# A change to a kernel

A Trainium2 kernel in Tile. Each change is traced through the code before it is run; then its result is given, and at the end why.

## The inputs

From the reference program:

~~~python
D_MODEL = 2048
BATCH = 1
SEQ = 512
DEPTH = 1
CHUNK = 64
N_META = 16
SSM_WIDTH = D_MODEL // 2
SSM_GROUP = 16
SSM_GROUPS = SSM_WIDTH // SSM_GROUP
SSM_STATE = 64
SB_WIDTH = D_MODEL // 2
SB_HEADS = 8
SB_HEAD_DIM = SB_WIDTH // SB_HEADS
Q_BLOCK = 128
IN_WIDTH = 2 * SSM_WIDTH + 4 * SB_WIDTH
DEEPNORM_ALPHA = (2.0 * DEPTH) ** 0.25
DEEPNORM_BETA = (8.0 * DEPTH) ** -0.25
LN_EPS = 1e-5
DT_MIN = 1e-3
DT_MAX = 1e-1
kernel_name = "hybrid_s5_stickbreaking_gated_deepnorm"
~~~

The reference program's inputs, by name, type and shape:

~~~text
x: float32 [1, 512, 2048]
meta_tokens: float32 [16, 2048]
w_in: float32 [1, 2048, 6144]
ssm_lambda_re: float32 [1, 64, 64]
ssm_lambda_im: float32 [1, 64, 64]
ssm_log_dt: float32 [1, 64]
ssm_b_re: float32 [1, 64, 64, 16]
ssm_b_im: float32 [1, 64, 64, 16]
ssm_c_re: float32 [1, 64, 16, 64]
ssm_c_im: float32 [1, 64, 16, 64]
ssm_d: float32 [1, 64, 16]
w_glu: float32 [1, 1024, 2048]
b_glu: float32 [1, 2048]
w_branch_ssm: float32 [1, 1024, 2048]
w_branch_sb: float32 [1, 1024, 2048]
w_gate: float32 [1, 2048, 4096]
b_gate: float32 [1, 4096]
w_out: float32 [1, 2048, 2048]
ln_gain: float32 [1, 2048]
ln_bias: float32 [1, 2048]
~~~

## The kernel

This version passes the check below. Parts that the changes do not touch are left out, as marked.

~~~python
from contextlib import ExitStack
import concourse.bass as bass
import concourse.tile as tile
from concourse import mybir
from concourse._compat import with_exitstack
F32 = mybir.dt.float32
F32R = mybir.dt.float32r
BF16 = mybir.dt.bfloat16
I32 = mybir.dt.int32
ACTF = mybir.ActivationFunctionType
ALU = mybir.AluOpType
PSUM = bass.MemoryType.PSUM
DRAM = bass.MemoryType.DRAM
P = 128
D = 2048
KT = D // P
T = 8
NK = 66
MK = 2
L = T * NK
S = 512
SK = S // T
NM = T * MK
HALF = ((0, 272), (272, L))
LP = 576
NT = 8
NG = 8
HOLD = 7
ALPHA = 2.0 ** 0.25
EPS = 1e-5
RMAGIC = 12582912.0
PIO2 = (1.5703125, 0.000483512878417968750, 3.13855707645416259766e-07, 6.0771005065061922e-11)
@with_exitstack
def kernel_body(
    ctx: ExitStack,
    tc: tile.TileContext,
    xT: bass.AP,
    xr: bass.AP,
    wst: bass.AP,
    lam: bass.AP,
    ldt: bass.AP,
    brep: bass.AP,
# ... lines 43 to 52 left out
):
    nc = tc.nc
    V, A, PE, SP, G = nc.vector, nc.scalar, nc.tensor, nc.sync, nc.gpsimd
    def pool(name, bufs=1, space=None, side=None):
        kw = dict(name=name, bufs=bufs)
        if space is not None:
            kw["space"] = space
        else:
            kw["reuse_waits"] = "tile"
            if side is not None:
                kw["side"] = side
        st = ExitStack()
        p = st.enter_context(tc.tile_pool(**kw))
        return p, st
    dram = ctx.enter_context(tc.tile_pool(name="dram", bufs=1, space=DRAM))
    acc_p = ctx.enter_context(tc.tile_pool(name="acc", bufs=4, space=PSUM))
    aux_p = ctx.enter_context(tc.tile_pool(name="aux", bufs=2, space=PSUM))
    aux2_p = ctx.enter_context(tc.tile_pool(name="aux2", bufs=1, space=PSUM))
    const = ctx.enter_context(tc.tile_pool(name="const", bufs=1))
    top = ctx.enter_context(tc.tile_pool(name="top", bufs=1, side="right"))
    top.tile([P, 24], F32, name="toppad")
    raw_p = ctx.enter_context(tc.tile_pool(name="raw", bufs=3))
    hi_p = ctx.enter_context(tc.tile_pool(name="hi", bufs=3))
    lo_p = ctx.enter_context(tc.tile_pool(name="lo", bufs=3))
    NCH = wst.shape[0]
    use, at_, br_ = list(range(96)), 112, []
    for kind, _ in MIX_ORDER:
        n_ = 4 if kind == "g" else 2
        (use if kind == "g" else br_).extend(range(at_, at_ + n_))
        at_ += n_
    use += list(range(96, 112)) + br_ + list(range(at_, NCH))
    def tt(out, a, b, op, eng=V):
        eng.tensor_tensor(out, a, b, op)
    def split_lo(lo, src, hi):
        tt(lo, src, hi.bitcast(F32), ALU.subtract)
    def aux(two=False):
        if two:
            return aux2_p.tile([P, 1024], F32, name="aux2")
        return aux_p.tile([P, 512], F32, name="aux")
# ... lines 92 to 94 left out
    held = {}
    def load_upto(c):
        while issued[0] <= min(c, NCH - 1):
            t = raw_p.tile([P, 1024], F32, tag="raw", name="raw")
            SP.dma_start(out=t, in_=wst[use[issued[0]]])
            raws[issued[0]] = t
            issued[0] += 1
    def prep_upto(c):
        while prepped[0] <= min(c, NCH - 1):
            i = prepped[0]
            t = raws.pop(i)
            hp, lp = held.get(i, (hi_p, lo_p))
            h = hp.tile([P, 1024], F32R, tag="hi", name="whi")
            lo = lp.tile([P, 1024], F32R, tag="lo", name="wlo")
            A.copy(h, t)
            split_lo(lo, t, h)
            his[i], los[i] = h, lo
            prepped[0] += 1
    def mm3(o, ah, al, bh, bl, start, stop):
        PE.matmul(o, ah, bh, start=start, stop=False)
        PE.matmul(o, ah, bl, start=False, stop=False)
        PE.matmul(o, al, bh, start=False, stop=stop)
    jk = lambda ap, n: ap.rearrange("p (j k) -> p j k", k=n)
    nat = lambda ap: ap.rearrange("p (k j) -> p j k", j=T)
    ud = [dram.tile([P, L], F32, name=f"ud{i}") for i in range(NT)]
    zd = [dram.tile([P, S], F32, name=f"zd{i}") for i in range(NT)]
    gd = [dram.tile([P, S], F32, name=f"gd{i}") for i in range(NT)]
    od = [dram.tile([P, S], F32, name=f"od{i}") for i in range(NT)]
    gtd = [dram.tile([P, S], F32, name=f"gtd{i}") for i in range(2 * KT)]
    sd = [dram.tile([16, NG * 240], F32, name=f"sd{i}") for i in range(NT)]
    pvd = [dram.tile([T, 64, 64], F32, name=f"pvd{r}") for r in range(2)]
# ... lines 126 to 129 left out
    def run_fillers():
        while fillers and fillers[0][0] <= piece[0]:
            fillers.pop(0)[1]()
    def schedule(items):
        fillers.extend((piece[0] + p_, f) for p_, f in items)
        fillers.sort(key=lambda t: t[0])
    def slot(pieces, finish=None, chunks=1, ahead=2):
        c = ctr[0]
        prep_upto(c + chunks - 1 + ahead)
        while pend:
            pend.pop(0)()
        h = [his.pop(c + x) for x in range(chunks)]
        lo = [los.pop(c + x) for x in range(chunks)]
        if chunks == 1:
            h, lo = h[0], lo[0]
        for k, f in enumerate(pieces):
            if k == 5 and ahead:
                load_upto(c + chunks - 1 + ahead + 3)
            run_fillers()
            f(h, lo)
            piece[0] += 1
        ctr[0] += chunks
        if finish is not None:
            pend.append(finish)
    with tc.manual_schedule():
        xp, x_st = pool("x", side="left")
        xp.tile([P, 48], F32, name="xpad")
        Xh = xp.tile([P, KT, LP], F32R, name="Xh")
        Xl = xp.tile([P, KT, LP], F32R, name="Xl")
        cp, c_st = pool("ssmc", side="right")
        ma, ma_st = pool("mainA", side="right")
        tp, t_st = pool("tmp", side="right")
        lr = tp.tile([P, P], F32, name="lr")
        li = tp.tile([P, P], F32, name="li")
        dt = tp.tile([P, P], F32, name="dt")
        xts = {}
        def load_x(c, n):
            xt = tp.tile([P, 2, L], F32, tag="xt", bufs=4, name="xt")
            SP.dma_start(out=xt[:, 0:n, :], in_=xT[:, c:c + n, :])
            xts[c] = xt[:, 0:n, :], n
            for e in range(1, n):
                xts[c + e] = xt[:, e:e + 1, :], 0
        def split_x(c):
            x, n = xts[c]
            r = x[:, 0, :].rearrange("p (j k) -> p j k", k=NK)[:, :, MK:NK]
            h, lo = jk(Xh[:, c, NM:L], SK), jk(Xl[:, c, NM:L], SK)
            A.copy(h, r)
            if n:
                m = x.rearrange("p c (j k) -> p c j k", k=NK)[:, :, :, 0:MK]
                mh_, ml_ = (t[:, c:c + n, 0:NM].rearrange("p c (j k) -> p c j k", k=MK) for t in (Xh, Xl))
                A.copy(mh_, m)
            split_lo(lo, r, h)
            if n:
                split_lo(ml_, m, mh_)
        held[3] = (tp, tp)
        first, last_ = slice(0, 256), slice(256, 1024)
        def load_part(c, cs_):
            if c not in raws:
                raws[c] = raw_p.tile([P, 1024], F32, tag="raw", name="raw")
            SP.dma_start(out=raws[c][:, cs_], in_=wst[c][:, cs_])
        def prep_part(c, cs_):
            if c not in his:
                his[c] = hi_p.tile([P, 1024], F32R, tag="hi", name="whi")
                los[c] = lo_p.tile([P, 1024], F32R, tag="lo", name="wlo")
            A.copy(his[c][:, cs_], raws[c][:, cs_])
            split_lo(los[c][:, cs_], raws[c][:, cs_], his[c][:, cs_])
        load_x(0, 1)
        load_part(0, first)
# ... lines 198 to 202 left out
        load_x(4, 2)
        for t_, src in ((dt, ldt), (lr, lam[0]), (li, lam[1])):
            SP.dma_start(out=t_, in_=src)
        load_x(6, 2)
# ... lines 207 to 213 left out
        ident = const.tile([P, P], F32, name="ident")
        sgn2 = const.tile([P, 2], F32, name="sgn2")
        sgn, nsgn = sgn2[:, 0:1], sgn2[:, 1:2]
        bg = const.tile([P, 16], F32, name="bg")
        bga = const.tile([P, 32], F32, name="bga")
        masku = const.tile([P, P], F32, name="masku")
        maskl = const.tile([P, P], F32, name="maskl")
        def load_const():
            SP.dma_start(out=ident, in_=cid)
            SP.dma_start(out=sgn2, in_=csgn)
            SP.dma_start(out=bg, in_=bglu)
            SP.dma_start(out=bga, in_=bgate)
            SP.dma_start(out=masku, in_=cmask)
        one = const.tile([P, 1], F32, name="one")
        G.memset(one, 1.0)
        nt_ = [0]
        def tmp(e, tag="g"):
            nt_[0] += 1
            return tp.tile([P, P], F32, tag="ds" + tag, bufs=11 if tag == "v" else 6, name=f"ds{nt_[0]}")
        def ts(o, a, s1, s2, op0, op1, e=V):
            e.tensor_scalar(o, a, s1, s2, op0, op1)
        def stt(o, a, s, b, op0, op1, e=V):
            if e is V:
                e.scalar_tensor_tensor(o, a, s, b, op0, op1)
            else:
                t = tp.tile([P, P], F32, tag="sttg", bufs=2, name="sttg")
                e.tensor_single_scalar(t, a, s, op0)
                tt(o, t, b, op1, e)
        def vexp(o, x0, e, tag):
            x = tmp(e, tag)
            ts(x, x0, -200.0, 100.0, ALU.max, ALU.min, e)
            yield
            n = tmp(e, tag)
            ts(n, x, 1.4426950408889634, RMAGIC, ALU.mult, ALU.add, e)
            yield
            ts(n, n, -RMAGIC, 0.0, ALU.add, ALU.add, e)
            yield
            r = tmp(e, tag)
            stt(r, n, -0.693359375, x, ALU.mult, ALU.add, e)
            yield
            stt(r, n, 2.12194440e-4, r, ALU.mult, ALU.add, e)
            yield
            q = tmp(e, tag)
            ts(q, r, 1.0 / 5040, 0.0, ALU.mult, ALU.add, e)
            yield
            for k, c in enumerate((1.0 / 720, 1.0 / 120, 1.0 / 24, 1.0 / 6, 0.5, 1.0)):
                stt(q, q, c, r, ALU.add, ALU.mult, e)
                yield
            n1 = tmp(e, tag)
            ts(n1, n, -126.0, 127.0, ALU.max, ALU.min, e)
            yield
            n2 = tmp(e, tag)
            tt(n2, n, n1, ALU.subtract, e)
            yield
            ts(n2, n2, -126.0, 127.0, ALU.max, ALU.min, e)
            yield
            s1 = tp.tile([P, P], I32, tag="ib", bufs=4, name="s1")
            ts(s1, n1, 127.0, 8388608.0, ALU.add, ALU.mult, e)
            yield
            s2 = tp.tile([P, P], I32, tag="ib", bufs=4, name="s2")
            ts(s2, n2, 127.0, 8388608.0, ALU.add, ALU.mult, e)
            yield
            stt(q, q, 1.0, s1.bitcast(F32), ALU.add, ALU.mult, e)
            yield
            tt(o, q, s2.bitcast(F32), ALU.mult, e)
            yield
        def vsincos(so, co, th, e, tag):
            n = tmp(e, tag)
            ts(n, th, 0.6366197723675814, RMAGIC, ALU.mult, ALU.add, e)
            yield
            ts(n, n, -RMAGIC, 0.0, ALU.add, ALU.add, e)
# ... lines 285 to 307 left out
            c = tmp(e, tag)
            ts(c, z, 2.443315711809948e-5, -1.388731625493765e-3, ALU.mult, ALU.add, e)
            yield
            tt(s, s, z, ALU.mult, e)
# ... lines 312 to 321 left out
            yield
            ts(c, c, 1.0, 0.0, ALU.add, ALU.add, e)
            yield
            m = tmp(e, tag)
            ts(m, n, 0.25, RMAGIC, ALU.mult, ALU.add, e)
            yield
            ts(m, m, -RMAGIC, 0.0, ALU.add, ALU.add, e)
            yield
            stt(m, m, -4.0, n, ALU.mult, ALU.add, e)
# ... lines 331 to 337 left out
            al = tmp(e, tag)
            ts(al, m2, 4.0, 0.0, ALU.is_equal, ALU.add, e)
            yield
            stt(al, m2, 0.0, al, ALU.is_equal, ALU.subtract, e)
# ... lines 342 to 357 left out
        def cmul(orr, oi, ar, ai, br, bi, shape, e):
# ... lines 359 to 363 left out
            if e not in cmt:
                if e is G:
                    cmt[e] = [hs[:, 256 * (k % 2):256 * (k % 2 + 1)] for k in range(4)]
                else:
                    t = [tp.tile([P, 2, L], F32, tag="xt", bufs=4, name=f"cmv{k}") for k in range(2)]
# ... lines 369 to 379 left out
        def power_table(tr, ti, n, w, e):
            m = 1
            while m < n:
                c = min(m, n - m)
                yield from cmul(
                    tr[:, m + 1:m + 1 + c, :], ti[:, m + 1:m + 1 + c, :],
                    tr[:, 1:1 + c, :], ti[:, 1:1 + c, :],
                    tr[:, m:m + 1, :].to_broadcast([P, c, w]),
                    ti[:, m:m + 1, :].to_broadcast([P, c, w]),
                    [P, c, w], e,
                )
                m += c
        mag = tp.tile([P, P], F32, name="mag")
        sn = tp.tile([P, P], F32, name="sn")
        cs = tp.tile([P, P], F32, name="cs")
        th = tp.tile([P, P], F32, name="th")
        be1 = cp.tile([P, T, 64], F32, name="be1")
        be2 = cp.tile([P, T, 64], F32, name="be2")
        frc = cp.tile([P, 64, 2], F32, name="frc")
        fic = cp.tile([P, 64, 2], F32, name="fic")
        mg8 = cp.tile([P, 64], F32, name="mg8")
        ebr = cp.tile([P, T, 64], F32, name="ebr")
        ebi = cp.tile([P, T, 64], F32, name="ebi")
        ear = cp.tile([P, 9, 64], F32, name="ear")
        eai = cp.tile([P, 9, 64], F32, name="eai")
        d0 = cp.tile([P, NG, NK], F32, name="d0")
        ut = cp.tile([P, NG * NK + 64], F32, name="ut")
        hs = cp.tile([P, NG * NK + 64], F32, name="hs")
        zer = tp.tile([16, 112], F32, name="zer")
        def params_a():
            yield from vexp(dt, dt, G, "g")
            tt(mag, lr, dt, ALU.mult, G)
            tt(th, li, dt, ALU.mult, G)
        def params_v():
            gens = [vsincos(sn, cs, th, V, "v"), vexp(mag, mag, V, "m")]
            while gens:
                for g in list(gens):
                    try:
                        next(g)
                    except StopIteration:
                        gens.remove(g)
                yield
        def params_g():
            tt(mg8, mag[:, 0:64], mag[:, 0:64], ALU.mult, G)
            tt(mg8, mg8, mg8, ALU.mult, G)
            tt(mg8, mg8, mg8, ALU.mult, G)
            yield from params_e()
        def params_w():
            pwr = tp.tile([P, T + 1, P], F32, name="pwr")
            pwi = tp.tile([P, T + 1, P], F32, name="pwi")
            V.memset(pwr[:, 0, :], 1.0)
            V.memset(pwi[:, 0, :], 0.0)
            tt(pwr[:, 1, :], mag, cs, ALU.mult)
            tt(pwi[:, 1, :], mag, sn, ALU.mult)
            yield
            den, d2, rden, nr, e1, e2 = (tmp(V, "m") for _ in range(6))
            fr = tp.tile([P, P], F32, name="fr")
            fi = tp.tile([P, P], F32, name="fi")
            tt(den, lr, lr, ALU.mult)
            tt(d2, li, li, ALU.mult)
            tt(den, den, d2, ALU.add)
            yield
            V.reciprocal(rden, den)
            ts(nr, pwr[:, 1, :], -1.0, 0.0, ALU.add, ALU.add)
            yield
            tt(fr, nr, lr, ALU.mult)
            tt(e1, pwi[:, 1, :], li, ALU.mult)
            tt(fi, pwi[:, 1, :], lr, ALU.mult)
            tt(e2, nr, li, ALU.mult)
            yield
            tt(fr, fr, e1, ALU.add)
# ... lines 451 to 453 left out
            yield
            yield from power_table(pwr, pwi, T, P, V)
            A.activation(be1, pwr[:, 0:T, 0:64], ACTF.Copy, scale=sgn)
            A.activation(be2, pwi[:, 0:T, 0:64], ACTF.Copy, scale=-1.0)
            A.copy(frc[:, :, 0], fr[:, 0:64])
            A.activation(fic[:, :, 0], fi[:, 0:64], ACTF.Copy, scale=nsgn)
            yield
            f4 = tmp(V, "m")[:, 0:64]
            yield from cmul(frc[:, :, 1], f4, fr[:, 0:64], fi[:, 0:64], pwr[:, 4, 0:64], pwi[:, 4, 0:64], [P, 64], V)
            A.activation(fic[:, :, 1], f4, ACTF.Copy, scale=nsgn)
            yield
            pvt = tp.tile([P, 2, L], F32, tag="xt", bufs=4, name="pvt")
            pvr, pvi = (pvt[0:64, k, 0:512].rearrange("p (a b) -> p a b", b=64) for k in range(2))
            yield from cmul(
                pvr, pvi, pwr[0:64, 1:T + 1, 64:128], pwi[0:64, 1:T + 1, 64:128],
                fr[0:64, None, 64:128].to_broadcast([64, T, 64]),
# ... lines 470 to 474 left out
        def params_e():
            u0r, u0i = tmp(G)[:, 0:64], tmp(G)[:, 0:64]
            G.tensor_copy(u0r, cs[:, 0:64])
            ts(u0i, sn[:, 0:64], sgn, 0.0, ALU.mult, ALU.add, G)
            for step in range(6):
                if step == 3:
                    G.tensor_copy(ebr[:, 1, :], u0r)
                    G.tensor_copy(ebi[:, 1, :], u0i)
                u1r, u1i = tmp(G)[:, 0:64], tmp(G)[:, 0:64]
                yield from cmul(u1r, u1i, u0r, u0i, u0r, u0i, [P, 64], G)
                u0r, u0i = u1r, u1i
            G.tensor_copy(ear[:, 1, :], u0r)
            G.tensor_copy(eai[:, 1, :], u0i)
            yield from power_table(ebr, ebi, T - 1, 64, G)
            yield from power_table(ear, eai, 8, 64, G)
        def drain(g):
            for _ in g:
                pass
        G.memset(zer, 0.0)
        G.memset(d0, 0.0)
        G.memset(ut[:, NG * NK:], 0.0)
        G.memset(hs[:, NG * NK:], 0.0)
        for t_, v_ in ((ebr, 1.0), (ebi, 0.0), (ear, 1.0), (eai, 0.0)):
            G.memset(t_[:, 0, :], v_)
        def steps(g, at, end, n):
            def one_(g=g):
                next(g, None)
            return [(at + ((end - at) * k) // n, one_) for k in range(n)] + [(end, lambda: drain(g))]
        gv_, gw_ = params_v(), params_w()
        pvt_ = []
        def store_pv():
            for src, dst in pvt_:
                SP.dma_start(out=dst.rearrange("j g p -> g j p"), in_=src)
        schedule(
            [(18, lambda: [SP.dma_start(out=sd[i].rearrange("c (g t) -> c g t", t=240)[:, :, 0:112],
                                            in_=zer[:, None, :].to_broadcast([16, NG, 112]))
                           for i in range(NT)])]
            + [(2, lambda: drain(params_a())), (3, lambda: ts(maskl, masku, -1.0, 1.0, ALU.mult, ALU.add, G))]
            + steps(gv_, 19, 35, 40)
            + [(35, lambda: drain(params_g()))]
            + steps(gw_, 35, 60, 37)
            + [(61, store_pv)]
        )
        mp = None
        def open_main():
            nonlocal mp
            t_st.close()
            mp, st = pool("mainB", side="right")
            at = []
            for nm in ("h", "l"):
                at.append(mp.tile([P, 5, 256], F32R, name=f"at{nm}"))
            return st, at
        def tb(nm, shape, dt_=F32, bufs=1):
            return mp.tile(shape, dt_, tag=nm, bufs=bufs, name=nm)
        def ta(nm, shape, dt_=F32, bufs=1):
            return ma.tile(shape, dt_, tag=nm, bufs=bufs, name=nm)
        tiles = [{} for _ in range(NT)]
        def ssm_load(i):
            gs = slice(NG * i, NG * (i + 1))
            W = tiles[i]
            def f1():
                pp = tb("X1", [P, 2, NG, 64])
                W["pr"], W["pi"] = pp[:, 0], pp[:, 1]
                for r in range(2):
                    SP.dma_start(
                        out=pp[:, r].rearrange("p g q -> p (g q)"),
                        in_=bass.AP(pvd[r].tensor, pvd[r].offset + NG * 64 * i, [[4096, T], [0, 16], [1, NG * 64]]),
                    )
            def f2():
                bb_ = tb("X2", [P, 2, NG, 64])
                W["br"], W["bi"] = bb_[:, 0], bb_[:, 1]
                W["dd"] = tb("dd", [32, NG, 16])
                SP.dma_start(out=W["dd"], in_=dsk[:, gs, :])
                SP.dma_start(out=bb_, in_=brep[:, :, gs, :])
                cb = tb("cb", [P, 4, NG, 16])
                SP.dma_start(out=cb, in_=cbst[:, :, gs, :])
                for k, nm in enumerate(("c1", "c2", "b1", "b2")):
                    W[nm] = cb[:, k]
            def f3():
                ec = W["ec"] = tb("ec", [P, NG, 72])
                es = W["es"] = tb("es", [P, NG, 72])
                t1, t2 = tb("tA", [P, NG, 72]), tb("tB", [P, NG, 72])
                sh = [P, NG, 9, 8]
                v4 = lambda t: t.rearrange("p g (a b) -> p g a b", b=8)
                va = lambda t: t[:, :, gs].rearrange("p a g -> p g a")[:, :, :, None].to_broadcast(sh)
                vb = lambda t: t[:, :, gs].rearrange("p b g -> p g b")[:, :, None, :].to_broadcast(sh)
                tt(v4(t1), va(ear), vb(ebr), ALU.mult)
                tt(v4(t2), va(eai), vb(ebi), ALU.mult)
                tt(ec, t1, t2, ALU.subtract)
                t3, t4 = tb("tA", [P, NG, 72]), tb("tB", [P, NG, 72])
                tt(v4(t3), va(ear), vb(ebi), ALU.mult)
                tt(v4(t4), va(eai), vb(ebr), ALU.mult)
                tt(es, t3, t4, ALU.add)
            return f1, f2, f3
        def ssm_stages(i):
            gs = slice(NG * i, NG * (i + 1))
            W = tiles[i]
            def s0():
                SP.dma_start(
                    out=ut[:, 0:NG * NK],
                    in_=bass.AP(ud[i].tensor, ud[i].offset, [[NK, T], [L, P], [1, NK]]),
                )
            def s1():
                vt = W["vt"] = tb("vt", [P, NG, 2, 64])
                t1, t2 = tb("tA", [P, NG, 64]), tb("tB", [P, NG, 64])
                tt(t1, W["pr"], W["br"], ALU.mult)
                tt(t2, W["pi"], W["bi"], ALU.mult)
                tt(vt[:, :, 0, :], t1, t2, ALU.subtract)
                t3, t4 = tb("tA", [P, NG, 64]), tb("tB", [P, NG, 64])
                tt(t3, W["pr"], W["bi"], ALU.mult)
                tt(t4, W["pi"], W["br"], ALU.mult)
                tt(vt[:, :, 1, :], t3, t4, ALU.add)
            def s1b():
                bb = W["bb"] = tb("bb", [P, NG, 2, 16])
                t5 = tb("tA", [P, NG, 2, 16])
                sh = [P, NG, 2, 16]
                tt(bb, W["b1"][:, :, None, :].to_broadcast(sh), frc[:, gs, :, None].to_broadcast(sh), ALU.mult)
                tt(t5, W["b2"][:, :, None, :].to_broadcast(sh), fic[:, gs, :, None].to_broadcast(sh), ALU.mult)
                tt(bb, bb, t5, ALU.add)
                dd = W["dd"]
                tt(dd, dd, ident[0:32, None, 0:16].to_broadcast([32, NG, 16]), ALU.mult)
            def s2(k):
                def f():
                    if k == 0:
                        W["ot"] = tb("ot", [P, NG, T, 16])
                        W["o2"] = tb("X1", [P, NG, T, 16])
                    if k < 2:
                        o, c, b = ((W["ot"], "c1", be1), (W["o2"], "c2", be2))[k]
                        tt(
                            o,
                            W[c][:, :, None, :].to_broadcast([P, NG, T, 16]),
                            b[:, :, gs].rearrange("p t g -> p g t")[:, :, :, None].to_broadcast([P, NG, T, 16]),
                            ALU.mult,
                        )
                    else:
                        tt(W["ot"], W["ot"], W["o2"], ALU.add)
                return f
            def s3():
                r = aux(True)
                rv = r[0:32, 0:512].rearrange("p (g t) -> p g t", t=64)
                for g in range(NG):
                    PE.matmul(
                        rv[:, g, :], W["bb"][:, g].rearrange("p v c -> p (v c)"),
                        W["ot"][:, g, 0:4].rearrange("p t c -> p (t c)"),
                        start=True, stop=True,
                    )
                W["rv"] = rv
            def s3b():
                rv = W["rv"]
                sev = tb("X1", [32, NG, 64])
                A.copy(sev[:, :, 16:64], rv[:, :, 16:64])
                tt(sev[:, :, 0:16], rv[:, :, 0:16], W["dd"], ALU.add)
                A.dma_start(
                    out=bass.AP(sd[i].tensor, sd[i].offset + 112, [[64, 2], [240, 16 * NG], [1, 64]]),
                    in_=sev.rearrange("p g t -> p (g t)"),
                )
            def s4():
                W["mt"] = tb("X2", [P, NG, P])
                SP.dma_start(
                    out=W["mt"],
                    in_=bass.AP(sd[i].tensor, sd[i].offset,
                                [[16, T], [NG * 240, 16], [240, NG], [1, P]]),
                )
                A.copy(d0[:, :, 1:NK], mg8[:, gs, None].to_broadcast([P, NG, NK - 1]))
            def s5():
                vp = aux(True).rearrange("p (g t) -> p g t", t=P)
                for g in range(NG):
                    PE.matmul(
                        vp[:, g, 0:NK], W["vt"][:, g].rearrange("p r q -> p (r q)"),
                        ut[:, g * NK:g * NK + NK], start=True, stop=True,
                    )
                W["vp"] = vp
            def s5a():
                vp = W["vp"]
                ec, es = W["ec"][:, :, 0:NK], W["es"][:, :, 0:NK]
                w1, w2 = tb("tA", [P, NG, NK]), tb("tB", [P, NG, NK])
                tt(w1, vp[:, :, 0:NK], ec, ALU.mult)
                tt(w2[0:64], vp[64:128, :, 0:NK], es[0:64], ALU.mult)
                tt(w2[64:128], vp[0:64, :, 0:NK], es[64:128], ALU.mult)
                W["w"] = (w1, w2)
            def s5b():
                w1, w2 = W["w"]
                tt(w1, w1, w2, ALU.add)
                zz = W["zz"] = tb("zz", [P, NG, NK])
                fl = lambda t: t.rearrange("p g k -> p (g k)")
                V.tensor_tensor_scan(fl(zz), fl(d0), fl(w1), 0.0, ALU.mult, ALU.add)
            def s5c():
                ec, es, zz = W["ec"][:, :, 0:NK], W["es"][:, :, 0:NK], W["zz"]
                hv = hs[:, 0:NG * NK].rearrange("p (g k) -> p g k", k=NK)
                h2 = tb("tB", [P, NG, NK])
                tt(h2[0:64], zz[64:128], es[0:64], ALU.mult)
                tt(h2[64:128], zz[0:64], es[64:128], ALU.mult)
                h1 = tb("tA", [P, NG, NK])
                tt(h1, zz, ec, ALU.mult)
                tt(hv, h1, h2, ALU.subtract)
            def s7():
                yp = aux(True).rearrange("p (g t) -> p g t", t=P)
                for g in range(NG):
                    PE.matmul(
                        yp[:, g, 0:SK], W["ot"][:, g].rearrange("p t c -> p (t c)"),
                        hs[:, g * NK + MK - 1:g * NK + MK - 1 + SK], start=True, stop=False,
                    )
                    PE.matmul(
                        yp[:, g, 0:SK], W["mt"][:, g, :],
                        ut[:, g * NK + MK:g * NK + MK + SK], start=False, stop=True,
                    )
                W["yp"] = yp
            def s7b():
                y = W["y"] = tb("zz", [P, NG, SK])
                A.copy(y, W["yp"][:, :, 0:SK])
            def s8():
                y = W["y"]
                t1 = tb("tA", [P, NG, SK])
                tt(t1, y, y, ALU.mult)
                V.tensor_scalar(t1, t1, 0.044715, 1.0, ALU.mult, ALU.add)
                tt(t1, t1, y, ALU.mult)
                sg = W["sg"] = tb("tB", [P, NG, SK])
                A.activation(sg, t1, ACTF.Sigmoid, scale=1.5957691216057308)
            def s9():
                z = tb("tA", [P, NG, SK])
                tt(z, W["y"], W["sg"], ALU.mult)
                A.dma_start(
                    out=bass.AP(zd[i].tensor, zd[i].offset, [[SK, T], [S, P], [1, SK]]),
                    in_=z.rearrange("p g k -> p (g k)"),
                )
            a = [(13, s1), (16, s1b), (20, s2(0)), (24, s2(1)), (26, s2(2)), (34, s3), (36, s3b), (39, s4)]
            if i == 0:
                a = [(24, s1), (27, s1b), (29, s2(0)), (31, s2(1)), (33, s2(2)), (37, s3), (39, s3b), (42, s4)]
            return [(0, s0)] + a + [
                (50, s5), (52, s5a), (55, s5b), (57, s5c), (66, s7), (69, s7b), (71, s8), (74, s9)]
        SCALE = 1.0 / float(P) ** 0.5
        NKEY = [16 + 128 * (b + 1) for b in range(4)]
        KOFF = [0, 144, 416, 816]
        heads = {}
        def att_stages(h):
            hd = heads[h]
            W = {}
            ev = []
            def evac(dst, src):
                A.copy(dst[0], src)
                ev.append((dst, src))
            def evb():
                for dst, src in ev:
                    split_lo(dst[1], src, dst[0])
                ev.clear()
            def v1():
                vp = aux()
                for m in range(4):
                    PE.transpose(vp[:, m * P:(m + 1) * P], hd["vT"][:, 16 + m * P:16 + (m + 1) * P], ident)
                vh = W["vh"] = tb("vh", [P, 5, P], F32R)
                vl = W["vl"] = tb("vl", [P, 5, P], F32R)
                v4 = vp.rearrange("p (m d) -> p m d", d=P)
                evac([vh[:, 1:5, :], vl[:, 1:5, :]], v4)
            def v0():
                vp = aux()[0:16, 0:128]
                PE.transpose(vp, hd["vT"][:, 0:16], ident)
                evac([W["vh"][0:16, 0, :], W["vl"][0:16, 0, :]], vp)
                W["A"] = tb("Aall", [P, 1344])
            def zblk(b):
                def f():
                    n = NKEY[b]
                    qs = slice(128 * b, 128 * (b + 1))
                    cuts = [(0, 264), (264, 264)] if b == 3 else [(0, max(n, 256))]
                    sg = tb("sg", [P, L])
                    kp = tb("kp", [P, L], F32, 2)
                    for k0, kn in cuts:
                        o = aux()[:, 0:kn]
                        ks = slice(k0, k0 + kn)
                        PE.matmul(o, hd["qh"][:, qs], hd["kh"][:, ks], start=True, stop=False)
                        PE.matmul(o, hd["qh"][:, qs], hd["kl"][:, ks], start=False, stop=False)
                        PE.matmul(o, hd["ql"][:, qs], hd["kh"][:, ks], start=False, stop=True)
                        kn = min(kn, n - k0)
                        A.activation(kp[:, k0:k0 + kn], o[:, 0:kn], ACTF.Sigmoid, scale=-SCALE)
                        A.activation(sg[:, k0:k0 + kn], o[:, 0:kn], ACTF.Sigmoid, scale=SCALE)
                    W[b] = sg, kp
                return f
            def zb(b):
                def f():
                    n = NKEY[b]
                    sg, kp = W.pop(b)
                    ab = W["A"][:, KOFF[b]:KOFF[b] + n]
                    V.memset(ab[:, n - 1:n], 1.0)
                    dg = slice(n - 128, n)
                    tt(kp[:, dg], kp[:, dg], masku, ALU.max)
                    V.tensor_tensor_scan(
                        ab[:, 0:n - 1][:, ::-1], kp[:, 1:n][:, ::-1], one.to_broadcast([P, n - 1]), 1.0,
                        ALU.mult, ALU.mult,
                    )
                    tt(sg[:, dg], sg[:, dg], maskl, ALU.mult)
                    tt(ab, ab, sg[:, 0:n], ALU.mult)
                return f
            def trA(o, b, m):
                k0 = KOFF[b] + (0 if m == 0 else 16 + 128 * (m - 1))
                kn = 16 if m == 0 else 128
                PE.transpose(o, W["A"][:, k0:k0 + kn], ident)
            def t01():
                ps = aux()
                trA(ps[:, 0:128], 0, 1)
                trA(ps[:, 128:256], 1, 1)
                trA(ps[:, 256:384], 1, 2)
                evac([t[:, 1, :] for t in at], ps[:, 0:256])
                evac([t[:, 4, 128:256] for t in at], ps[:, 256:384])
            def t0():
                ps = aux()
                for b in range(4):
                    trA(ps[0:16, 128 * b:128 * (b + 1)], b, 0)
                evac([t[0:16, 2, :] for t in at], ps[0:16, 0:256])
                evac([t[0:16, 0, :] for t in at], ps[0:16, 256:512])
            def t23a():
                ps = aux()
                for m in (1, 2):
                    for b in (2, 3):
                        o = 256 * (m - 1) + 128 * (b - 2)
                        trA(ps[:, o:o + 128], b, m)
                evac([t[:, 1:3, :] for t in at], ps.rearrange("p (m q) -> p m q", q=256))
            def t23b():
                ps = aux()
                trA(ps[:, 0:128], 2, 3)
                trA(ps[:, 128:256], 3, 3)
                trA(ps[:, 256:384], 3, 4)
                evac([t[:, 3, :] for t in at], ps[:, 0:256])
                evac([t[:, 4, 128:256] for t in at], ps[:, 256:384])
            def av(hb):
                def f():
                    o = aux()
                    keys = [(0, 2), (1, 1), (2, 4)] if hb == 0 else [(m, m) for m in range(5)]
                    for x, (m, sl) in enumerate(keys):
                        r = slice(0, 16) if m == 0 else slice(0, P)
                        mm3(o[:, 0:256], W["vh"][r, m, :], W["vl"][r, m, :], at[0][r, sl, :], at[1][r, sl, :],
                            x == 0, x == len(keys) - 1)
                    W["o"] = o
                return f
            def avb(hb):
                def f():
                    o = W["o"]
                    if hb == 0:
                        W["og"] = ta("gsig", [P, S])
                    ks = slice(32 * hb, 32 * (hb + 1))
                    tt(jk(W["og"], SK)[:, :, ks], nat(o[:, 0:256]), jk(hd["gs"], SK)[:, :, ks], ALU.mult)
                    if hb == 1:
                        A.dma_start(out=od[h], in_=W["og"])
                return f
# ... lines 817 to 819 left out
        def new_acc():
            return acc_p.tile([P, 512], F32, name="acc")
        def unit_full(finish, ahead=2):
            aa = [new_acc() for _ in range(2)]
            for half in range(2):
                def mk(kk, half=half):
                    def f(h, lo):
                        c = 8 * half + kk
                        ws = slice(kk * P, (kk + 1) * P)
                        for e, (x0, x1) in enumerate(HALF):
                            mm3(aa[e][:, 0:x1 - x0], h[:, ws], lo[:, ws], Xh[:, c, x0:x1], Xl[:, c, x0:x1],
                                c == 0, c == KT - 1)
                    return f
                slot([mk(kk) for kk in range(8)], (lambda: finish(aa)) if half else None, ahead=ahead)
        def unit_real(finish):
            a = new_acc()
            for half in range(2):
                def mk(kk, half=half):
                    def f(h, lo):
                        c = 8 * half + kk
                        ws = slice(kk * P, (kk + 1) * P)
                        mm3(a, h[:, ws], lo[:, ws], Xh[:, c, NM:L], Xl[:, c, NM:L],
                            c == 0, c == KT - 1)
                    return f
                slot([mk(kk) for kk in range(8)], (lambda: finish(a)) if half else None)
        def parts(t, aa):
            n = t[:, NM:L].rearrange("p (k j) -> p j k", j=T)
            yield n[:, 0:4, :], jk(aa[0][:, NM:272], SK)
            yield n[:, 4:8, :], jk(aa[1][:, 0:256], SK)
            yield t[:, 0:NM].rearrange("p (k j) -> p j k", j=T), jk(aa[0][:, 0:NM], MK)
        late = [lambda c=c: split_x(c) for c in range(1, KT)]
        early = []
        def unit_pair(fa, fb):
            acs = [[new_acc() for _ in range(2)] for _ in range(2)]
            for half in range(2):
                def mk(kk, half=half):
                    def f(h, lo):
                        c = 8 * half + kk
                        ws = slice(kk * P, (kk + 1) * P)
                        for x in range(2):
                            for e, (x0, x1) in enumerate(HALF):
                                mm3(acs[x][e][:, 0:x1 - x0], h[x][:, ws], lo[x][:, ws],
                                    Xh[:, c, x0:x1], Xl[:, c, x0:x1], c == 0, c == KT - 1)
                    return f
                slot([mk(kk) for kk in range(8)], (lambda: (fa(acs[0]), fb(acs[1]))) if half else None,
                     chunks=2, ahead=0)
        schedule([(k, lambda c=c: load_x(c, 2)) for k, c in ((2, 8), (3, 10), (4, 12), (6, 14))]
                 + [(max(c - 2, 0), late[c - 1]) for c in range(2, KT)]
                 + [(0, lambda: load_upto(2)), (1, lambda: load_upto(3)), (2, load_const), (5, lambda: prep_upto(2)),
                    (6, lambda: prep_upto(3)), (9, lambda: load_upto(5)), (11, lambda: prep_upto(4)),
                    (13, lambda: load_upto(7)), (14, lambda: prep_upto(5))])
        at = None
        for i in range(NT):
            def fin_u(aa, i=i):
                u = ta("us", [P, L])
                uj = jk(u, NK)[:, ::-1, :]
                A.copy(uj[:, 0:4, MK:NK], jk(aa[0][:, NM:272], SK))
                A.copy(uj[:, 4:8, MK:NK], jk(aa[1][:, 0:256], SK))
                A.copy(uj[:, :, 0:MK], jk(aa[0][:, 0:NM], MK))
                A.dma_start(out=ud[i], in_=u)
            def fin_g(a, i=i):
                t = ta("gsig", [P, S])
                A.activation(t, a, ACTF.Sigmoid)
                g_ = ta("gs", [P, S], F32, 2)
                tt(g_, a, t, ALU.mult)
                heads.setdefault(i, {})["gs"] = g_
            def fin_v(aa, i=i):
                v = ta("vT", [P, L])
                for d, a in parts(v, aa):
                    A.copy(d, a)
                heads.setdefault(i, {})["vT"] = v
            def fin_k(aa, i=i):
                kh, kl = ta("kh", [P, L], F32R), ta("kl", [P, L], F32R)
                for (d, a), (l_, _) in zip(parts(kh, aa), parts(kl, aa)):
                    A.copy(d, a)
                    split_lo(l_, a, d)
                heads[i]["kh"], heads[i]["kl"] = kh, kl
            def fin_q(a, i=i):
                qh, ql = ta("qh", [P, S], F32R), ta("ql", [P, S], F32R)
                A.copy(nat(qh), jk(a, SK))
                split_lo(nat(ql), jk(a, SK), nat(qh))
                heads[i]["qh"], heads[i]["ql"] = qh, ql
            if i == 0:
                unit_pair(fin_u, fin_v)
                unit_real(fin_g)
            else:
                unit_full(fin_u)
                unit_real(fin_g)
                unit_full(fin_v)
            unit_full(fin_k)
            unit_real(fin_q)
            run_fillers()
            assert not fillers, fillers
            if i == 0:
                mb_st, at = open_main()
                f1, f2, f3 = ssm_load(0)
                schedule([(3, f2), (4, f1), (46, f3), (17, lambda: [V.tensor_copy(a[:, 4, 0:128], d0[:, 0:2, 0:64]) for a in at])])
            schedule(ssm_stages(i) + att_stages(i))
            if i < NT - 1:
                f1, f2, f3 = ssm_load(i + 1)
                schedule([(45, f1), (61, f3), (72, f2)])
        def fin_gs(a, j):
            t = zst["p"].tile([P, S], F32, tag="gsg", bufs=2, name="gsg") if zst else ta("us", [P, L])[:, 0:S]
            A.activation(t, a, ACTF.Sigmoid)
            tt(t, a, t, ALU.mult)
            A.dma_start(out=gd[j], in_=t)
        zst = {}
        def load_z(j):
            if not zst:
                mb_st.close()
                ma_st.close()
                c_st.close()
                zst["so"], zst["so_st"] = pool("so", side="right")
                zst["p"], zst["st"] = pool("z", side="right")
                zst["h"] = zst["p"].tile([P, NT, S], F32R, name="zh")
                zst["l"] = zst["p"].tile([P, NT, S], F32R, name="zl")
            t = zst["p"].tile([P, S], F32, tag="zt", bufs=1, name="zt")
            SP.dma_start(out=t, in_=zd[j])
            A.copy(zst["h"][:, j, :], t)
            split_lo(zst["l"][:, j, :], t, zst["h"][:, j, :])
        schedule([(80 + 6 * j, lambda j=j: load_z(j)) for j in range(NT)])
        for j in range(NT):
            unit_real(lambda a, j=j: fin_gs(a, j))
# ... lines 943 to 945 left out
        sh_ = zst["so"].tile([P, NT, S], F32R, name="sh")
        sl_ = zst["so"].tile([P, NT, S], F32R, name="sl")
        tmpl = lambda nm, b=1: zst["p"].tile([P, S], F32, tag=nm, bufs=b, name=nm)
        def fin_gate(a, j):
            t = tmpl("gsg", 2)
            A.activation(t, a, ACTF.Sigmoid, bias=bga[:, j:j + 1])
            A.dma_start(out=gtd[j], in_=t)
# ... lines 953 to 959 left out
        mh = mp_.tile([P, KT, S], F32R, name="mh")
        ml = mp_.tile([P, KT, S], F32R, name="ml")
        ohp, oh_st = pool("oh", side="left")
        oh_ = ohp.tile([P, NT, S], F32R, name="oh")
        ol_ = ohp.tile([P, NT, S], F32R, name="ol")
        def unit_act(src, finish):
            a = new_acc()
            def mk(kk):
                def f(h, lo):
                    ws = slice(kk * P, (kk + 1) * P)
                    mm3(a, h[:, ws], lo[:, ws], src[0][:, kk, :], src[1][:, kk, :], kk == 0, kk == 7)
                return f
            slot([mk(kk) for kk in range(8)], lambda: finish(a))
        hold = {}
        def fin_ga(a, j):
            hold["a"] = a
            hold["t2"] = tmpl("zt")
            SP.dma_start(out=hold["t2"], in_=gd[j])
        def fin_gb(a, j):
            t = tmpl("gsg", 2)
            A.activation(t, a, ACTF.Sigmoid, bias=bg[:, 8 + j:9 + j])
            t1 = tmpl("gsg", 2)
            V.scalar_tensor_tensor(t1, hold["a"], bg[:, j:j + 1], t, ALU.add, ALU.mult)
            tt(t1, t1, hold["t2"], ALU.mult)
            A.copy(sh_[:, j, :], t1)
            split_lo(sl_[:, j, :], t1, sh_[:, j, :])
        def load_o(j):
            t = ohp.tile([P, S], F32, tag="otl", bufs=1, name="otl")
            SP.dma_start(out=t, in_=od[j])
            A.copy(oh_[:, j, :], t)
            split_lo(ol_[:, j, :], t, oh_[:, j, :])
        schedule([(12 + 12 * j, lambda j=j: load_o(j)) for j in range(NT)])
        for j in range(NT):
            unit_act((zh, zl), lambda a, j=j: fin_ga(a, j))
# ... lines 994 to 998 left out
        def load_gates(j):
            g = gts[j] = ctp.tile([P, 2, S], F32, tag="gt", bufs=3, name="gt")
            for e in range(2):
                SP.dma_start(out=g[:, e, :], in_=gtd[KT * e + j])
        def fin_ys(a, j):
            g = gts[j]
            tt(g[:, 0, :], a, g[:, 0, :], ALU.mult)
        def fin_yb(a, j):
            g = gts.pop(j)
            tt(g[:, 1, :], a, g[:, 1, :], ALU.mult)
            tt(g[:, 0, :], g[:, 0, :], g[:, 1, :], ALU.add)
            A.copy(mh[:, j, :], g[:, 0, :])
            split_lo(ml[:, j, :], g[:, 0, :], mh[:, j, :])
        load_gates(0)
        load_gates(1)
        schedule([(16 * j - 10, lambda j=j: load_gates(j)) for j in range(2, KT)])
        for j in range(KT):
            unit_act((sh_, sl_), lambda a, j=j: fin_ys(a, j))
# ... lines 1017 to 1029 left out
        xs = [fp.tile([P, D], F32, name=f"xs{t}") for t in range(4)]
        bs = [fp.tile([P, 4, 6], F32, name=f"bs{t}") for t in range(4)]
        gain = fp.tile([P, D], F32, name="gain")
        bias = fp.tile([P, D], F32, name="bias")
        xro, oro = xr.rearrange("(k j) d -> j k d", j=T), out[0].rearrange("(k j) d -> j k d", j=T)
        def load_xs(t):
            for y in range(2):
                SP.dma_start(out=xs[t][SK * y:SK * (y + 1), :], in_=xro[2 * t + y])
# ... lines 1038 to 1040 left out
        wu = fp.tile([P, 1], F32, name="wu")
        def fin_out(a, n, t):
            ns = slice(512 * n, 512 * (n + 1))
            V.scalar_tensor_tensor(xs[t][:, ns], xs[t][:, ns], ALPHA, a, ALU.mult, ALU.add)
        def stats(n, t):
            V.bn_stats(bs[t][:, n, :], xs[t][:, 512 * n:512 * (n + 1)])
        def ln(t):
            ag = fp.tile([P, 2], F32, tag="ag", bufs=2, name="ag")
            V.bn_aggr(ag, bs[t].rearrange("p n s -> p (n s)"))
            v = fp.tile([P, 1], F32, tag="v", bufs=2, name="v")
            V.tensor_scalar(v, ag[:, 1:2], EPS, 0.0, ALU.add, ALU.add)
            sq_ = fp.tile([P, 1], F32, tag="sq", bufs=2, name="sq_")
            A.activation(sq_, v, ACTF.Sqrt)
            r = fp.tile([P, 1], F32, tag="r", bufs=2, name="r")
            e = fp.tile([P, 1], F32, tag="e", bufs=2, name="e")
# ... lines 1056 to 1066 left out
            for k, c_ in enumerate(cols):
# ... lines 1068 to 1071 left out
                for y in range(2):
                    (A if t == 3 and y else SP).dma_start(out=oro[2 * t + y][:, d], in_=xs[t][SK * y:SK * (y + 1), d])
        def out_piece(aa, t, e, q, x=None):
            def f(h, lo):
                if x is not None:
                    h, lo = h[x], lo[x]
                c = 2 * q + e
                ws = slice(512 * e, 512 * (e + 1))
                ts_ = slice(P * t, P * (t + 1))
                mm3(aa[t], mh[:, c, ts_], ml[:, c, ts_], h[:, ws], lo[:, ws], c == 0, c == KT - 1)
            return f
        for n in range(4):
# ... lines 1084 to 1088 left out
            for q in range(8 if n < 3 else 8 - HOLD):
                def fin(n=n, aa=aa):
                    for t in range(4):
                        fin_out(aa[t], n, t)
                        stats(n, t)
# ... lines 1094 to 1101 left out
        lo = [los.pop(c + x) for x in range(HOLD)]
# ... lines 1103 to 1109 left out
MIX_ORDER = []
# ... lines 1111 to 1127 left out
def kernel(x, meta_tokens, w_in, ssm_lambda_re, ssm_lambda_im, ssm_log_dt,
# ... lines 1129 to 1139 left out
    def units(w):
        k, m = w.shape
        return w.reshape(k // 1024, 8, P, m // P, P).transpose(3, 0, 2, 1, 4).reshape(m // P, k // 1024, P, 1024)
# ... lines 1143 to 1170 left out
    rep = lambda a: np.tile(a.transpose(2, 0, 1), (T, 1, 1))
# ... lines 1172 to 1187 left out
    args = [nc.dram_tensor(k, a.shape, _mybir.dt.from_np(a.dtype), kind="ExternalInput").ap() for k, a in arrays.items()]
    args.append(nc.dram_tensor("out", (1, S, D), F32, kind="ExternalOutput").ap())
# ... lines 1190 to 1194 left out
~~~

## The check

Each version is built for the chip and then run in the instruction-level simulator with its race detector on. The run must end, and the outputs must be finite and agree with the reference within bounds. A version can fail by a data race, a semaphore race, a deadlock, NaN or inf, wrong values, a read of memory that it has not written, or a refusal by the build. The simulator fills memory that was never written with NaN and refuses most reads of bytes that still belong to an earlier tile. Tile gives a tile its slot at its first write; tiles of one tag take their slots in the order in which the code first writes them, while other ready work may be reordered; a deadlock over slots is found when the kernel is built.

## Change 1, to the kernel above

~~~diff
--- before.py
+++ after.py
@@ -21,7 +21,7 @@
 S = 512
 SK = S // T
 NM = T * MK
-HALF = ((0, 272), (272, L))
+HALF = ((0, 256), (256, L))
 LP = 576
 NT = 8
 NG = 8
@@ -172,11 +172,11 @@
         def split_x(c):
             x, n = xts[c]
             r = x[:, 0, :].rearrange("p (j k) -> p j k", k=NK)[:, :, MK:NK]
-            h, lo = jk(Xh[:, c, NM:L], SK), jk(Xl[:, c, NM:L], SK)
+            h, lo = jk(Xh[:, c, 0:S], SK), jk(Xl[:, c, 0:S], SK)
             A.copy(h, r)
             if n:
                 m = x.rearrange("p c (j k) -> p c j k", k=NK)[:, :, :, 0:MK]
-                mh_, ml_ = (t[:, c:c + n, 0:NM].rearrange("p c (j k) -> p c j k", k=MK) for t in (Xh, Xl))
+                mh_, ml_ = (t[:, c:c + n, S:L].rearrange("p c (j k) -> p c j k", k=MK) for t in (Xh, Xl))
                 A.copy(mh_, m)
             split_lo(lo, r, h)
             if n:
@@ -407,9 +407,10 @@
         hs = cp.tile([P, NG * NK + 64], F32, name="hs")
         zer = tp.tile([16, 112], F32, name="zer")
         def params_a():
-            yield from vexp(dt, dt, G, "g")
-            tt(mag, lr, dt, ALU.mult, G)
-            tt(th, li, dt, ALU.mult, G)
+            yield from vexp(dt, dt, V, "m")
+            tt(mag, lr, dt, ALU.mult)
+            tt(th, li, dt, ALU.mult)
+            yield
         def params_v():
             gens = [vsincos(sn, cs, th, V, "v"), vexp(mag, mag, V, "m")]
             while gens:
@@ -509,11 +510,12 @@
             [(18, lambda: [SP.dma_start(out=sd[i].rearrange("c (g t) -> c g t", t=240)[:, :, 0:112],
                                             in_=zer[:, None, :].to_broadcast([16, NG, 112]))
                            for i in range(NT)])]
-            + [(2, lambda: drain(params_a())), (3, lambda: ts(maskl, masku, -1.0, 1.0, ALU.mult, ALU.add, G))]
-            + steps(gv_, 19, 35, 40)
-            + [(35, lambda: drain(params_g()))]
-            + steps(gw_, 35, 60, 37)
-            + [(61, store_pv)]
+            + steps(params_a(), 3, 10, 22)
+            + [(7, lambda: ts(maskl, masku, -1.0, 1.0, ALU.mult, ALU.add, G))]
+            + steps(gv_, 10, 26, 52)
+            + [(26, lambda: drain(params_g()))]
+            + steps(gw_, 27, 54, 37)
+            + [(55, store_pv)]
         )
         mp = None
         def open_main():
@@ -697,9 +699,9 @@
                     out=bass.AP(zd[i].tensor, zd[i].offset, [[SK, T], [S, P], [1, SK]]),
                     in_=z.rearrange("p g k -> p (g k)"),
                 )
-            a = [(13, s1), (16, s1b), (20, s2(0)), (24, s2(1)), (26, s2(2)), (34, s3), (36, s3b), (39, s4)]
+            a = [(13, s1), (16, s1b), (20, s2(0)), (24, s2(1)), (26, s2(2)), (38, s3), (40, s3b), (46, s4)]
             if i == 0:
-                a = [(24, s1), (27, s1b), (29, s2(0)), (31, s2(1)), (33, s2(2)), (37, s3), (39, s3b), (42, s4)]
+                a = [(24, s1), (27, s1b), (29, s2(0)), (31, s2(1)), (33, s2(2)), (44, s3), (46, s3b), (52, s4)]
             return [(0, s0)] + a + [
                 (50, s5), (52, s5a), (55, s5b), (57, s5c), (66, s7), (69, s7b), (71, s8), (74, s9)]
         SCALE = 1.0 / float(P) ** 0.5
@@ -838,15 +840,16 @@
                     def f(h, lo):
                         c = 8 * half + kk
                         ws = slice(kk * P, (kk + 1) * P)
-                        mm3(a, h[:, ws], lo[:, ws], Xh[:, c, NM:L], Xl[:, c, NM:L],
+                        mm3(a, h[:, ws], lo[:, ws], Xh[:, c, 0:S], Xl[:, c, 0:S],
                             c == 0, c == KT - 1)
                     return f
                 slot([mk(kk) for kk in range(8)], (lambda: finish(a)) if half else None)
         def parts(t, aa):
-            n = t[:, NM:L].rearrange("p (k j) -> p j k", j=T)
-            yield n[:, 0:4, :], jk(aa[0][:, NM:272], SK)
-            yield n[:, 4:8, :], jk(aa[1][:, 0:256], SK)
-            yield t[:, 0:NM].rearrange("p (k j) -> p j k", j=T), jk(aa[0][:, 0:NM], MK)
+            n = t[:, NM:L].rearrange("p (k j) -> p k j", j=T)
+            kj = lambda ap, n_: ap.rearrange("p (j k) -> p k j", k=n_)
+            yield n[:, :, 0:4], kj(aa[0][:, 0:256], SK)
+            yield n[:, :, 4:8], kj(aa[1][:, 0:256], SK)
+            yield t[:, 0:NM].rearrange("p (k j) -> p k j", j=T), kj(aa[1][:, 256:272], MK)
         late = [lambda c=c: split_x(c) for c in range(1, KT)]
         early = []
         def unit_pair(fa, fb):
@@ -873,9 +876,9 @@
             def fin_u(aa, i=i):
                 u = ta("us", [P, L])
                 uj = jk(u, NK)[:, ::-1, :]
-                A.copy(uj[:, 0:4, MK:NK], jk(aa[0][:, NM:272], SK))
+                A.copy(uj[:, 0:4, MK:NK], jk(aa[0][:, 0:256], SK))
                 A.copy(uj[:, 4:8, MK:NK], jk(aa[1][:, 0:256], SK))
-                A.copy(uj[:, :, 0:MK], jk(aa[0][:, 0:NM], MK))
+                A.copy(uj[:, :, 0:MK], jk(aa[1][:, 256:272], MK))
                 A.dma_start(out=ud[i], in_=u)
             def fin_g(a, i=i):
                 t = ta("gsig", [P, S])
@@ -896,8 +899,10 @@
                 heads[i]["kh"], heads[i]["kl"] = kh, kl
             def fin_q(a, i=i):
                 qh, ql = ta("qh", [P, S], F32R), ta("ql", [P, S], F32R)
-                A.copy(nat(qh), jk(a, SK))
-                split_lo(nat(ql), jk(a, SK), nat(qh))
+                kj = lambda ap: ap.rearrange("p (k j) -> p k j", j=T)
+                ak = a.rearrange("p (j k) -> p k j", k=SK)
+                A.copy(kj(qh), ak)
+                split_lo(kj(ql), ak, kj(qh))
                 heads[i]["qh"], heads[i]["ql"] = qh, ql
             if i == 0:
                 unit_pair(fin_u, fin_v)
@@ -917,7 +922,7 @@
             schedule(ssm_stages(i) + att_stages(i))
             if i < NT - 1:
                 f1, f2, f3 = ssm_load(i + 1)
-                schedule([(45, f1), (61, f3), (72, f2)])
+                schedule([(54, f1), (61, f3), (72, f2)])
         def fin_gs(a, j):
             t = zst["p"].tile([P, S], F32, tag="gsg", bufs=2, name="gsg") if zst else ta("us", [P, L])[:, 0:S]
             A.activation(t, a, ACTF.Sigmoid)
~~~

### Trace

1. The diff, in order.
- `HALF` goes from (0,272),(272,528) to (0,256),(256,528): column ranges of `Xh`/`Xl` and extents in the `acc` banks.
- `split_x`: real columns go to 0:512, meta columns to 512:528.
- `params_a`: from G with tag `dsg` to V with tag `dsm`; it gains a final `yield`.
- Parameter schedule: `params_a` over pieces 3..10, `maskl` at 7, `gv_` 10..26, `params_g` 26, `gw_` 27..54, `store_pv` 55.
- `ssm_stages`: s3, s3b, s4 at 38, 40, 46; for i=0 at 44, 46, 52 (tags `X1`, `X2`, pool `aux2`, `sd`, `d0`).
- `unit_real` reads columns 0:S.
- `parts`, `fin_u`, `fin_q`: new slices and axis orders.
- `f1` of the next tile moves from 45 to 54 (tag `X1`).

2. `HALF` widths. `aa[e][:, 0:x1-x0]` takes 256 columns for e=0 and 272 for e=1, at 4 bytes 1024 and 1088 bytes, inside the 2 KiB bank that the Trainium skill (PSUM) gives one matmul output. The group still starts at c=0 and stops at c=15, and each accumulator is its own `[P, 512]` tile, so no `start` clears another group's bits. The two widths are the old ones swapped.

3. `split_x`. Is every X column that a matmul reads written? `h` is `jk(Xh[:, c, 0:512], 64)`, shape (8, 64), matching `r` with k = 2..65. The meta view of 512:528 with k=2 is (c, 8, 2), matching `m`. Together they cover 0..527. For a two-chunk load such as c=8, `n` is 2, so meta for 8 and 9 is written when 8 is split; chunk 9 carries `n`=0 and writes only its real part. Chunk 9 is split at piece 7 and first read at piece 9. The last, c=15, is split at 13 and read at 15. `LP`=576 leaves room. The call for c=0 and c=1 falls in left-out lines; the edit sits inside `split_x`, so any call gets the new layout.

4. `unit_real`. Columns 0:512 hold (j, k) with k of 64, the same order as the old 16:528. The accumulator therefore keeps its meaning for `fin_g`, `fin_gs` and `fin_gate`.

5. `parts`. `aa[0]` holds X columns 0..255, that is j 0..3. `kj(aa[0][:, 0:256], 64)` has shape (64, 4), and `n[:, :, 0:4]` is (64, 4). Element (k=5, j=2): source column 2*64+5=133, destination 16+5*8+2=58, the natural token position. `aa[1]` 0:256 is j 4..7, to `n[:, :, 4:8]`. `aa[1]` 256:272 is X 512:528, (j, k) with k=2; it lands as (k, j) in t[0:16], all 16 filled. Are the strided PSUM reads legal? Step 64 fp32 elements is 256 bytes, element aligned, one partition dim; ScalarE and VectorE may read PSUM so. The skill's cacheline notes concern speed only. `kh` and `kl` cover 0..527 before `zblk` reads them.

6. `fin_u`. `uj[:, 0:4, 2:66]` is (4, 64) from `aa[0]` 0:256; `uj[:, 4:8, 2:66]` from `aa[1]` 0:256; `uj[:, :, 0:2]` is (8, 2) from `aa[1]` 256:272. The reversal on j applies as before. All 528 columns of `u` are written before the DMA.

7. `fin_q`. `ak` is (64, 8), `kj(qh)` is (64, 8) over contiguous (k j). It is the transpose of both sides of the old pairing, so each element lands at the same address. `split_lo` takes the same views, with one PSUM input.

8. `params_a` on V. Tiles x, n, r, q, n1, n2 are six in tag `dsm`, which has `bufs`=6; s1, s2 are two in `ib` of 4. Does any seventh tile of `dsm` get written while one of the six is still to be read? The next writer is `vexp(mag, ...)` inside `gv_`. Yields in `vexp`: 6 up to q, 6 in the loop, 7 after, total 19; the added `yield` makes 20. `steps(params_a(), 3, 10, 22)` gives 22 nexts plus a drain at 10, so it is finished there. The list puts this drain before the `gv_` items at key 10, and `fillers.sort` is stable. All six are dead by then. Ops and immediates match the V path already used for `mag`, so the int32 outputs are no new operand kind. `dt` is read at the first op and written at the last; its DMA is issued before the schedule.

9. Later parameter order. `th` and `mag` are written at the end of `params_a`, first read by `gv_`. `gv_` takes 52 nexts and a drain at 26, listed before `params_g` at 26, so G reads complete `mag`, `cs`, `sn`, with Tile's cross-engine waits. `gw_` starts at 27. `vsincos` is partly left out; the drain finishes it whatever its yield count. `maskl` at 7 reads `masku`, loaded by `load_const` at 2. Could `gw_` claim `xt` slots early? Its V `cmul` comes after 27, and the last `split_x` is at 13. `gw_` drains at 54 and `store_pv` follows at 55, before the 64 pieces of i=0 end, so the assert on `fillers` holds and `t_st.close()` comes later.

10. `X1`, one buffer. i≥1: `pr` read by s1 at 13, `o2` written at 20, last read at 26, `sev` written at 40, next `pp` at 54, read in the next round. i=0: s1 24, `o2` 29..33, `sev` 46, next `pp` 54. An `f1` left at 45 would have preceded `sev` at 46 and put the new `pr` at risk; 54 keeps the order. No slot wait points forward in the issued order.

11. `X2`, `aux2`, `d0`. `mt` is written at 46 (52 for i=0), after s1 has read `br`; s7 reads it at 66, next `bb_` is at 72. `aux2` has one buffer: s3 44 / s3b 46 finish before s5 at 50; for i≥1 38/40. s4 at 52 writes `d0` and s5b reads it at 55. At key 52 s4 precedes s5a in the list, and they share nothing harmful. `d0` zeros copied into `at` at 17 are read before s4 at 52. The `sd` store in s3b still precedes the load in s4, on A then SP; the DRAM tile's dependency carries the wait as before the move.

12. `tA`/`tB` around i=0: s1 24, s1b 27, `f3` 46, s5a 52, s5b 55, s5c 57, next `f3` 61. s3b and s4 take neither tag. The added V work between X splits touches only `tp` tiles, and each waits on work issued earlier. Removing `vexp` from G can only drop the `sttg` scratch.

13. Weighing. Nothing followed leads to a failure. The riskiest new access is the meta slice `aa[1][:, 256:272]`, closed by `(256, L)` together with the `S:L` write in `split_x`; next is the reuse of `X1`, closed by `(54, f1)`. Remaining doubt lies in unseen lines that might still use the old X columns. The forecast is that the version passes.

Verdict before the run: it passes the check (chance of passing: 90 in 100).

### Result

The version passed the check. It also gave the right result on a Trainium2 chip.

## Why change 1 passed

A near version deadlocked:

~~~text
DeadlockException: Deadlock detected!
Tile X1_1520 (needed by I-1521, InstTensorCopy from kernel.py::627) is waiting for a slot of tag 'X1' (without tag= or offset=, a tile's tag is its name) of pool 'mainB' (bufs=1); all of that tag's slots are held by X1_1499.
Tile aux2_1560 (needed by I-1561, InstMatmult from kernel.py::644) is waiting for a slot of tag 'aux2' (without tag= or offset=, a tile's tag is its name) of pool 'aux2' (bufs=1); all of that tag's slots are held by aux2_1475.
If the tiles on a line above must be live at the same time, raise bufs= for their tag or give some of them another tag.
  line 1195, in kernel: with _tile.TileContext(nc) as tc:
~~~

From that version to this one:

~~~diff
--- before.py
+++ after.py
@@ -923,5 +923,5 @@
             if i < NT - 1:
                 f1, f2, f3 = ssm_load(i + 1)
-                schedule([(45, f1), (61, f3), (72, f2)])
+                schedule([(54, f1), (61, f3), (72, f2)])
         def fin_gs(a, j):
             t = zst["p"].tile([P, S], F32, tag="gsg", bufs=2, name="gsg") if zst else ta("us", [P, L])[:, 0:S]
~~~

The weakest place is tag `X1` in pool `mainB`, with one buffer. In round 0 the change moves s3b to 46, and s3b writes `sev`, an `X1` tile. `f1` writes the next tile's `pp` under the same tag. Its slot is freed only after s1 of tile 1 has read `W["pr"]` and `W["pi"]`, at 13 in the next round. `schedule([(54, f1), (61, f3), (72, f2)])` puts `pp` after `sev`.

The near version differs only in `(45, f1)`. There, in round 0, `pp` takes the slot one piece before `sev`. The message reports X1_1520, needed by a copy, waiting on X1_1499. Of the `X1` tiles, `pp` is first written by a DMA and `o2` by a `tensor_tensor`, so the one needed by a copy is `sev` in `A.copy(sev[:, :, 16:64], ...)`, waiting on `pp`. It also reports aux2_1560 waiting on aux2_1475: likely the `vp` of s5 behind the `rv` of s3, which s3b can no longer read. s1 of tile 1 stands later in the code, so no slot comes free.

In the kernel before the change, `(45, f1)` was safe because s3b came at 39 in round 0 and at 36 otherwise. Rounds from 1 on now have s3b at 40, so only round 0 needed the move.

The rule comes from the checker's slot rule and the message: tiles of one tag are first written in code order, and a tile waits for a held slot.

The trace in hindsight. Step 10 decided it: "54 keeps the order" of `sev` and the next `pp`. The near run bears the order out, but its outcome is a deadlock at build: the step's phrase "put the new `pr` at risk" names the wrong fault, since `sev` waits for the slot and never overwrites `pr`.

Step 10 is false in "`o2` written at 20" and in "`o2` 29..33" as writing times. The calls for `o2` stand in s2(0), which writes only `ot`; its first write is in s2(1), at 24, and at 31 in round 0. Its last reads, 26 and 33, are right, so the order stands.

The counts recheck: 19 yields plus one, source column 133 to column 58, `store_pv` at 55 before piece 64.

Steps 3, 9 and 13 left something to unprinted lines (early `split_x` calls, `vsincos`, old X columns); the simulator pass and the right chip result settle those for this version.

To carry over. When stages sharing a one-buffer tag are rescheduled, list each tile's first write and last read per round, the special first round included. Check that a prefetch for the next round does not take the slot before this round's last tile of that tag.
